# A change to a kernel

A Trainium2 kernel in Tile. Each change is traced through the code before it is run; then its result is given, and at the end why.

## The inputs

From the reference program:

~~~python
D_MODEL = 1024
BATCH = 1
SEQ = 256
DEPTH = 1
DEC_BATCH = 1
DEC_SEQ = 1024
PAST_LEN = 128
MIX_WIDTH = D_MODEL
MLA_WIDTH = MIX_WIDTH // 2
NA_WIDTH = MIX_WIDTH - MLA_WIDTH
MLA_HEADS = 8
MLA_V_DIM = MLA_WIDTH // MLA_HEADS
MLA_NOPE_DIM = 64
MLA_ROPE_DIM = 32
MLA_QK_DIM = MLA_NOPE_DIM + MLA_ROPE_DIM
Q_LORA_RANK = 384
KV_LORA_RANK = 256
ROPE_THETA = 10000.0
Q_BLOCK = 128
NA_HEADS = 8
NA_HEAD_DIM = NA_WIDTH // NA_HEADS
GRID_W = 64
NA_KH = 8
NA_KW = 16
IN_COLS = Q_LORA_RANK + KV_LORA_RANK + MLA_ROPE_DIM + 3 * NA_WIDTH
D_FF = int(math.ceil(8 * D_MODEL / 3 / 256)) * 256
EPS = 1e-6
NEG_INF = -1e30
kernel_name = "hymba_mla_natten_encoder"
_drawn_inputs = setup_inputs
def setup_inputs(seed: int = 0) -> dict:
    key = jax.random.key(seed)
    ks = jax.random.split(key, 20)
    f32 = jnp.float32
    def w(k, shape, fan_in):
        return jax.random.normal(k, shape, f32) * (fan_in ** -0.5)
    def gain(k, shape):
        return 1.0 + 0.05 * jax.random.normal(k, shape, f32)
    L = DEPTH
    return {
        "x_prompt": jax.random.normal(ks[0], (BATCH, SEQ, D_MODEL), f32),
        "x_sample": jax.random.normal(ks[1], (DEC_BATCH, DEC_SEQ, D_MODEL), f32),
        "attn_norm_g": gain(ks[2], (L, D_MODEL)),
        "w_in": w(ks[3], (L, D_MODEL, IN_COLS), D_MODEL),
        "q_norm_g": gain(ks[4], (L, Q_LORA_RANK)),
        "kv_norm_g": gain(ks[5], (L, KV_LORA_RANK)),
        "w_uq": w(ks[6], (L, Q_LORA_RANK, MLA_HEADS * MLA_QK_DIM), Q_LORA_RANK),
        "w_ukv": w(ks[7], (L, KV_LORA_RANK, MLA_HEADS * (MLA_NOPE_DIM + MLA_V_DIM)), KV_LORA_RANK),
        "na_rpb": 0.1 * jax.random.normal(ks[8], (L, NA_HEADS, 2 * NA_KH - 1, 2 * NA_KW - 1), f32),
        "mla_out_g": gain(ks[9], (L, MLA_WIDTH)),
        "na_out_g": gain(ks[10], (L, NA_WIDTH)),
        "w_o": w(ks[11], (L, MIX_WIDTH, D_MODEL), MIX_WIDTH),
        "ffn_norm_g": gain(ks[12], (L, D_MODEL)),
        "w_gate": w(ks[13], (L, D_MODEL, D_FF), D_MODEL),
        "w_up": w(ks[14], (L, D_MODEL, D_FF), D_MODEL),
        "w_down": w(ks[15], (L, D_FF, D_MODEL), D_FF),
        "final_norm_g": gain(ks[16], (D_MODEL,)),
    }
def setup_inputs(seed=0):
    import zlib
    import numpy as np
    out = dict(_drawn_inputs(seed))
    spreads = {}
    factors = {}
    for name, (base, spread) in spreads.items():
        noise = np.random.default_rng([zlib.crc32(name.encode()), seed]).standard_normal(out[name].shape)
        drawn = base * np.exp(spread * noise) if base else spread * noise
        out[name] = __import__('jax').numpy.asarray(drawn.astype(out[name].dtype))
    for name, factor in factors.items():
        out[name] = (out[name] * factor).astype(out[name].dtype)
    return out
~~~

## The kernel

This version passes the check below. Parts that the changes do not touch are left out, as marked.

~~~python
import math
from contextlib import ExitStack
import numpy as np
import concourse.bass as bass
import concourse.tile as tile
from concourse import mybir
from concourse.masks import make_identity
from concourse._compat import with_exitstack
F32 = mybir.dt.float32
F32R = mybir.dt.float32r
AF = mybir.ActivationFunctionType
ALU = mybir.AluOpType
AX = mybir.AxisListType
PSUM = bass.MemoryType.PSUM
P = 128
D = 1024
NTOK_P, NTOK_S = 256, 1024
NTOK = NTOK_P + NTOK_S
NT = NTOK // P
KC = D // P
QR, KVR, RD = 384, 256, 32
CW = QR + KVR + RD
HEADS = 8
PAIRS = HEADS // 2
DH = 64
DFF = 2816
NF = DFF // P
EPS = 1e-6
NEG = -1e30
QSCALE = 96 ** -0.5
NSCALE = 0.125
CHUNKS = ((0, 256), (256, 512), (768, 512))
@with_exitstack
def encoder_trunk(ctx: ExitStack, tc: tile.TileContext, x_tm, x_T, g_attn, w_c, w_v, w_qk,
                  g_q, g_kv, w_qn, w_qr, w_k, w_uv, rpb_s, rpb_p, g_mix, w_o, g_ffn,
                  w_gate, w_up, w_down, g_fin, cos_k, sin_k, m_int, m_edge,
                  m_prompt, y):
# ... lines 38 to 43 left out
    act_d = {m: [tc.dram_tile([P, NTOK // 2], F32, name=f"act{m}_d{f}") for f in range(NF // 2)]
             for m in range(1, 8)}
    xm_d = [tc.dram_tile([P, D], F32, name=f"xm_d{t}") for t in range(NT)]
    def pool(name, bufs=1, side=None, space=None):
        kw = {"reuse_waits": "tile"}
        if side:
            kw["side"] = side
        if space:
            kw["space"] = space
        return tc.alloc_tile_pool(name=name, bufs=bufs, **kw)
    def load(out, in_):
        nc.sync.dma_start(out=out, in_=in_)
    def store(out, in_):
        nc.scalar.dma_start(out=out, in_=in_)
    def store_p(out, in_):
        nc.gpsimd.dma_start(out=out, in_=in_)
    def store_r(out, in_):
        nc.scalar.dma_start(out=out.bitcast(F32), in_=in_.bitcast(F32))
    def load_r(out, in_):
        nc.sync.dma_start(out=out.bitcast(F32), in_=in_.bitcast(F32))
    const = pool("const")
    ctx.enter_context(tc.manual_schedule(engines={mybir.EngineType.SP}))
    ident = const.tile([P, P], F32, name="ident")
    make_identity(nc, ident)
    ones = const.tile([P, P], F32, name="ones")
    nc.vector.memset(ones, 1.0)
    mhalf = const.tile([P, 2], F32, name="mhalf")
    nc.vector.memset(mhalf, -0.5)
    def rstd_of(out, ss, n):
        w = out.shape[1]
        nc.gpsimd.tensor_scalar(out=out, in0=ss, scalar1=1.0 / n, scalar2=EPS,
                                op0=ALU.mult, op1=ALU.add)
        nc.gpsimd.tensor_tensor(out=out, in0=out, in1=mhalf[:, 0:w], op=ALU.pow)
    def split_w(hi, lo, raw):
        nc.gpsimd.tensor_scalar(out=hi, in0=raw, scalar1=1.0, scalar2=1.0, op0=ALU.mult,
                                op1=ALU.mult)
        nc.gpsimd.tensor_tensor(out=lo, in0=raw, in1=hi, op=ALU.subtract)
    def split_ps(hi, lo, ps):
        i = nc.scalar.copy(out=hi, in_=ps)
        nc.vector.tensor_sub(out=lo, in0=ps, in1=hi)
        return i.ins
    def split_ps_scaled(hi, lo, ps, s):
        nc.scalar.activation(hi, ps, AF.Copy, scale=s)
        nc.vector.scalar_tensor_tensor(out=lo, in0=ps, scalar=s, in1=hi,
                                       op0=ALU.mult, op1=ALU.subtract)
    def mm3(out, sh, sl, mh, ml, first, last, onto=False):
        kw = {"skip_group_check": True} if onto else {}
        nc.tensor.matmul(out, lhsT=sh, rhs=mh, start=first, stop=False, **kw)
        nc.tensor.matmul(out, lhsT=sh, rhs=ml, start=False, stop=False, **kw)
        return nc.tensor.matmul(out, lhsT=sl, rhs=mh, start=False, stop=last, **kw).ins
    p1 = pool("p1")
    hT_h = p1.tile([P, KC, NTOK], F32R, name="hT_h")
    hT_l = p1.tile([P, KC, NTOK], F32R, name="hT_l")
# ... lines 97 to 101 left out
    ga = p1.tile([P, KC], F32, name="ga")
    gq_b = ra.tile([P, QR + KVR], F32, name="gq_b")
    ck = ra.tile([P, NT, RD], F32, name="ck")
    sk = ra.tile([P, NT, RD], F32, name="sk")
    wr = ra.tile([P, 2, 3, 256], F32R, name="wr")
    wc, step = [], {}
    HOLD = {(0, 768): (7, 2), (1, 0): (8, 2), (1, 256): (9, 0), (1, 768): (9, 1)}
    NU = 3
    def split_g(h, l, raw, kc):
        nc.scalar.activation(h, raw, AF.Copy, scale=ga[:, kc:kc + 1])
        nc.vector.scalar_tensor_tensor(out=l, in0=raw, scalar=ga[:, kc:kc + 1], in1=h,
                                       op0=ALU.mult, op1=ALU.subtract)
    def load_wc(kc):
        nm = ("wqk_raw", "wqk_h", "wqk_l", "wqk_h", "wqk_l")
        raw = (rb.tile([P, KC, P], F32, name=nm[kc], bufs=1 if kc == 0 else 2)
               .rearrange("p a b -> p (a b)")[:, 0:CW] if kc < 5 else
               rx.tile([P, CW], F32, name="wc_raw", bufs=2))
        load(raw, w_c[kc])
        h = ra.tile([P, CW], F32R, name=f"wc_h{kc}")
        l = ra.tile([P, CW], F32R, name=f"wc_l{kc}")
        split_g(h, l, raw, kc)
        wc.append((h, l))
    def split_x(t, xT, q=None):
        ks = slice(0, KC) if q is None else slice(4 * q, 4 * q + 4)
        sl = (slice(None), ks, slice(t * P, (t + 1) * P))
        nc.scalar.copy(out=hT_h[sl], in_=xT[:, ks])
        nc.vector.tensor_sub(out=hT_l[sl], in0=xT[:, ks], in1=hT_h[sl])
    def load_half(t, xT, q):
        load(xT[:, 4 * q:4 * q + 4], x_T[t, :, 4 * q:4 * q + 4])
    def rms_x(t):
        x = rx.tile([P, D], F32, name="x", bufs=2)
        load(x, x_tm[t * P:(t + 1) * P, :])
        ss = ra.tile([P, 1], F32, name="ssx", bufs=2)
        nc.scalar.activation(x, x, AF.Square, accum_out=ss)
        r = ra.tile([P, 1], F32, name="rx", bufs=4)
        rstd_of(r, ss, D)
        return r
    def scale_x(t, xT, r):
        rm = ra.tile([P, P], F32, name="r_m", bufs=1)
        nc.gpsimd.tensor_scalar(out=rm, in0=ones, scalar1=r, scalar2=1.0, op0=ALU.mult,
                                op1=ALU.mult)
        rr = px.tile([P, P], F32, name="rr", bufs=2)
        nc.tensor.matmul(rr, lhsT=rm, rhs=ident, start=True, stop=True)
        nc.vector.tensor_mul(out=xT, in0=xT, in1=rr.unsqueeze(1).to_broadcast([P, KC, P]))
        split_x(t, xT)
    def norm_tile(t):
        xT = (rb.tile([P, KC, P], F32, name="wqk_h", bufs=2) if t in (3, 4) else
              rx.tile([P, KC, P], F32, name="xT", bufs=3))
        load(xT, x_T[t])
        scale_x(t, xT, rms_x(t))
    def latents(t, r0=None):
        ts_ = slice(t * P, (t + 1) * P)
        pq = pa.tile([P, QR], F32, name="lat", bufs=4)
        pk = pa.tile([P, QR], F32, name="lat", bufs=4)[:, 0:KVR + RD]
        for kc in range(KC):
            wh, wl = wc[kc]
            f, e = kc == 0, kc == KC - 1
            mm3(pq, hT_h[:, kc, ts_], hT_l[:, kc, ts_], wh[:, 0:QR], wl[:, 0:QR], f, e)
            mm3(pk, hT_h[:, kc, ts_], hT_l[:, kc, ts_], wh[:, QR:], wl[:, QR:], f, e)
        ss = ra.tile([P, 2], F32, name="ssc", bufs=2)
        r = ra.tile([P, 2], F32, name="rc", bufs=2)
        c = ra.tile([P, CW], F32, name="c", bufs=2)
        junk = ra.tile([P, QR], F32, name="junk")
        kr = c[:, QR + KVR:]
        t2 = ra.tile([P, RD], F32, name="kr_t", bufs=2)
# ... lines 167 to 169 left out
        else:
            nc.scalar.activation(c[:, 0:QR], pq, AF.Copy, scale=r0)
            nc.vector.tensor_scalar(out=c[:, QR:], in0=pk, scalar1=r0, scalar2=1.0,
                                    op0=ALU.mult, op1=ALU.mult)
        nc.gpsimd.tensor_tensor(out=t2[:, 0:16], in0=kr[:, 16:32], in1=sk[:, t, 0:16], op=ALU.mult)
        nc.gpsimd.tensor_tensor(out=t2[:, 16:32], in0=kr[:, 0:16], in1=sk[:, t, 16:32], op=ALU.mult)
        nc.gpsimd.tensor_tensor(out=kr, in0=kr, in1=ck[:, t], op=ALU.mult)
        nc.scalar.activation(junk, c[:, 0:QR], AF.Square, accum_out=ss[:, 0:1])
        nc.scalar.activation(junk[:, 0:KVR], c[:, QR:QR + KVR], AF.Square, accum_out=ss[:, 1:2])
        nc.gpsimd.tensor_scalar(out=r[:, 0:1], in0=ss[:, 0:1], scalar1=1.0 / QR, scalar2=EPS,
                                op0=ALU.mult, op1=ALU.add)
        nc.gpsimd.tensor_scalar(out=r[:, 1:2], in0=ss[:, 1:2], scalar1=1.0 / KVR, scalar2=EPS,
                                op0=ALU.mult, op1=ALU.add)
        nc.gpsimd.tensor_tensor(out=r, in0=r, in1=mhalf, op=ALU.pow)
        nc.vector.scalar_tensor_tensor(out=c[:, 0:QR], in0=c[:, 0:QR], scalar=r[:, 0:1],
                                       in1=gq_b[:, 0:QR], op0=ALU.mult, op1=ALU.mult)
        nc.vector.scalar_tensor_tensor(out=c[:, QR:QR + KVR], in0=c[:, QR:QR + KVR],
                                       scalar=r[:, 1:2], in1=gq_b[:, QR:],
                                       op0=ALU.mult, op1=ALU.mult)
        nc.gpsimd.tensor_tensor(out=kr, in0=kr, in1=t2, op=ALU.add)
        stg = ra.tile([P, 2, 6, P], F32R, name="stg", bufs=2)
        tq = pa.tile([P, 4, P], F32, name="trc")
# ... lines 192 to 194 left out
        tk = pa.tile([P, 4, P], F32, name="trc")
# ... lines 196 to 199 left out
        for s in range(2):
            store_r(cT_d[s, :, :, ts_].rearrange("c p t -> p c t"), stg[:, s, 0:5])
            store_r(kr_d[s, :, ts_], stg[0:RD, s, 5])
        return stg
    def load_wr():
        for c in range(3):
            raw = rx.tile([P, CW], F32, name="wc_raw", bufs=2)[:, 0:256]
            load(raw, w_qr[:, c])
            split_w(wr[:, 0, c], wr[:, 1, c], raw)
    def rope_q(t, stg):
        ts_ = slice(t * P, (t + 1) * P)
        bank = pa.tile([P, 512], F32, name="pr")
        pr = bank[:, 0:256]
# ... lines 213 to 215 left out
        t1 = ra.tile([P, HEADS, RD], F32, name="qr1", bufs=2)
        t2 = ra.tile([P, HEADS, RD], F32, name="qr2", bufs=2)
# ... lines 218 to 222 left out
        nc.vector.tensor_mul(out=t2[:, :, 16:32], in0=pv[:, :, 0:16],
                             in1=sb[:, :, 16:32].to_broadcast([P, HEADS, 16]))
        nc.gpsimd.tensor_tensor(out=t1, in0=t1, in1=t2, op=ALU.add)
        tr = bank[:, 256:].rearrange("p (g t) -> p g t", g=2)
        for g in range(2):
            step[t, 2] = nc.tensor.transpose(tr[:, g], t1[:, 4 * g:4 * g + 4].rearrange("p h d -> p (h d)"), ident).ins
        sr = ra.tile([P, 2, 2, P], F32R, name="sr", bufs=2)
        split_ps_scaled(sr[:, 0], sr[:, 1], tr, QSCALE)
        for s in range(2):
            store_r(rope_d[:, s, :, ts_].rearrange("g p t -> p g t"), sr[:, s])
    xu = [rx.tile([P, KC, P], F32, name="xT", bufs=3) for _ in range(NU)]
    load_half(0, xu[0], 0)
# ... lines 235 to 237 left out
    for kc in range(KC):
# ... lines 239 to 249 left out
    load_wr()
    for t in range(NT):
        if NU < t + 3 < NT:
            norm_tile(t + 3)
        stg = latents(t, ru[t] if t < NU else None)
        if t < NU:
            scale_x(t, xu[t], ru[t])
        if t + 3 == NT:
            rx.release()
            px.release()
# ... lines 260 to 264 left out
    def qk_weights(i):
        raw = rb.tile([P, KC, P], F32, name="wqk_raw")
        load(raw, w_qk[i])
        wh = rb.tile([P, KC, P], F32R, name="wqk_h", bufs=2)
        wl = rb.tile([P, KC, P], F32R, name="wqk_l", bufs=2)
        nc.gpsimd.tensor_tensor(out=raw, in0=raw, op=ALU.mult,
                                in1=ga.unsqueeze(2).to_broadcast([P, KC, P]))
        split_w(wh, wl, raw)
        wqk[i] = wh, wl
    def qk_ftile(i):
        wh, wl = wqk[i]
        dst = rq if (i // 2) % 2 == 0 else rc
        nm = "qk"[i % 2]
        ab = [dst.tile([P, NTOK], F32R, name=f"{nm}{x}") for x in "ab"]
        kl = dst.tile([P, NTOK], F32R, name="kl") if nm == "k" else None
        for c0, cn in CHUNKS:
            o = pj.tile([P, 512], F32, name="pj", bufs=2)[:, 0:cn]
# ... lines 282 to 288 left out
            for u in range(2):
                own, oth = slice(64 * u, 64 * u + 64), slice(64 - 64 * u, 128 - 64 * u)
                if nm == "q":
                    nc.scalar.activation(ab[u][own, sl], o[own], AF.Copy, scale=NSCALE)
                    nc.vector.scalar_tensor_tensor(out=ab[u][oth, sl], in0=o[own], scalar=NSCALE,
                                                   in1=ab[u][own, sl], op0=ALU.mult,
                                                   op1=ALU.subtract)
                else:
# ... lines 297 to 306 left out
    V = rV.tile([P, NT, 512], F32, name="V")
    rv = pool("rv", side="right")
    wv = []
    for kc in range(KC):
        raw = rv.tile([P, 512], F32, name="wv_raw", bufs=6)
        load(raw, w_v[kc])
        h = rv.tile([P, 512], F32R, name=f"wv_h{kc}")
        l = rv.tile([P, 512], F32R, name=f"wv_l{kc}")
        split_g(h, l, raw, kc)
        wv.append((h, l))
    for t in range(NT):
        ts_ = slice(t * P, (t + 1) * P)
        pv = pb.tile([P, 512], F32, name="na_t", bufs=2)
        for kc in range(KC):
            mm3(pv, hT_h[:, kc, ts_], hT_l[:, kc, ts_], wv[kc][0], wv[kc][1],
                kc == 0, kc == KC - 1)
        nc.scalar.copy(out=V[:, t], in_=pv)
# ... lines 324 to 328 left out
    mi_s = rcm.tile([P, 2, 384], F32, name="mi_s")
    mp_s = rcm.tile([P, 2, 256], F32, name="mp_s")
    load(mi_s[:, 0], m_int)
    load(mi_s[:, 1], m_edge)
    qz = [[rcm.tile([P, P], F32R, name=f"qz{hh}{n}") for n in range(2)] for hh in range(2)]
    for hh in range(2):
        for z in qz[hh]:
            nc.gpsimd.memset(z[64 - 64 * hh:128 - 64 * hh].bitcast(F32), 0.0)
    load(mp_s, m_prompt)
    def na_bias(p):
        g = rcm.tile([P, 16, 2, 24], F32, name="g_s")
# ... lines 340 to 344 left out
        if p < PAIRS - 1:
            bs = rc.tile([P, 2, 2, 384], F32, name="b_s")
            bs = [bs[:, hh] for hh in range(2)]
            bp = rc.tile([P, 2, 2, 256], F32, name="b_p")
        else:
            bs = [rb.tile([P, KC, P], F32, name="wqk_h", bufs=2).rearrange("p a b -> p (a b)")
                  [:, 0:768].rearrange("p (e n) -> p e n", e=2) for _ in range(2)]
            bp = rb.tile([P, 2, 2, 256], F32, name="wqk_raw")
        for hh in range(2):
            gv = g[:, :, hh, :].rearrange("p r (g j) -> p g r j", j=8)
            for e in range(2):
                for gg in range(3):
                    nc.gpsimd.tensor_tensor(
                        out=bs[hh][:, e, gg * P:(gg + 1) * P].rearrange("p (r j) -> p r j", j=8),
                        in0=gv[:, gg],
                        in1=mi_s[:, e, gg * P:(gg + 1) * P].rearrange("p (r j) -> p r j", j=8),
                        op=ALU.add)
        gp = rcm.tile([P, 2, 4, 2, 64], F32, name="g_p")
        lp = PAIRS * 7 * 254
        for T in range(2):
# ... lines 365 to 368 left out
            for hh in range(2):
                for u in range(2):
                    us = slice(u * P, (u + 1) * P)
                    nc.gpsimd.tensor_tensor(
                        out=bp[:, T, hh, us].rearrange("p (r c) -> p r c", r=4),
                        in0=gp[:, T, :, hh, 32 * u:32 * u + 32],
                        in1=mp_s[:, T, us].rearrange("p (r c) -> p r c", r=4), op=ALU.add)
        return bs, bp
    def na_pair(p, bs, bp):
        (qa, qb, _), (ka, kb, kl) = qk[2 * p], qk[2 * p + 1]
        units = [("s", j) for j in range(8)] + [("p", j) for j in range(2)]
        for n_unit, (kind, j) in enumerate(units):
# ... lines 381 to 389 left out
            l = rc.tile([P, 2], F32, name="na_l", bufs=3)
            nm = rc.tile([P, 2], F32, name="na_m", bufs=3)
            o = pb.tile([P, 2, DH], F32, name="na_o", bufs=2)
            for hh in range(2):
                hs = slice(64 * hh, 64 * hh + 64)
                s = pb.tile([P, 384], F32, name="na_s", bufs=2)[:, 0:n]
                qs, ks = slice(qt * P, qt * P + P), slice(k0, k0 + n)
                q, k = (qa, ka) if hh == 0 else (qb, kb)
                z = qz[hh][n_unit % 2]
                nc.gpsimd.tensor_copy(out=z[hs], in_=q[hs, qs])
                nc.tensor.matmul(s, lhsT=q[:, qs], rhs=k[:, ks], start=True, stop=False)
                nc.tensor.matmul(s, lhsT=z, rhs=kl[:, ks], start=False, stop=True)
# ... lines 402 to 409 left out
                sb = rc.tile([P, 384], F32, name="na_sb", bufs=4)[:, 0:n]
                nc.vector.tensor_tensor_reduce(out=sb, in0=s, in1=bias, scale=-1.0, scalar=3e38,
                                               op0=ALU.add, op1=ALU.min,
                                               accum_out=nm[:, hh:hh + 1])
                nc.scalar.activation(sb, sb, AF.Exp, scale=-1.0, bias=nm[:, hh:hh + 1],
                                     accum_out=l[:, hh:hh + 1])
                tp = pb.tile([P, 384], F32, name="na_t", bufs=2)[:, 0:n]
                for i in range(len(kts)):
                    nc.tensor.transpose(tp[:, i * P:(i + 1) * P], sb[:, i * P:(i + 1) * P], ident)
                pt = rc.tile([P, 384], F32, name="na_pt", bufs=3)[:, 0:n]
# ... lines 420 to 423 left out
                h = 2 * p + hh
                for i, kt in enumerate(kts):
                    nc.tensor.matmul(o[:, hh], lhsT=pt[:, i * P:(i + 1) * P],
                                     rhs=V[:, kt, h * DH:(h + 1) * DH],
                                     start=i == 0, stop=i == len(kts) - 1)
            r = rc.tile([P, 2], F32, name="na_r", bufs=3)
            nc.vector.reciprocal(r, l)
            bt = rc.tile([P, 2, DH], F32, name="na_b", bufs=4)
# ... lines 432 to 448 left out
    lstack, rslot = [], {}
    for nm in ("lc", "lw", "ke", "kp", "qp", "p2", "qA", "lv0"):
        rslot[nm] = pool(nm)
        lstack.append(rslot[nm])
    for nm in ("qC", "rp", "lv1", "ko", "qB"):
        rslot[nm] = pool(nm, side="right")
        lstack.append(rslot[nm])
    lc, lw, p2, rp = (rslot[nm] for nm in ("lc", "lw", "p2", "rp"))
    k_slot = [[rslot["k" + x].tile([P, 2, 1024], F32R, name=f"mk{i}{x}") for i in range(2)]
              for x in "eo"]
    q_slot = [[rslot["q" + x].tile([P, 2, 512], F32R, name=f"mq{i}{x}") for i in range(2)]
              for x in "ABC"]
    qp_slot = [rslot["qp"].tile([P, 2, 256], F32R, name=f"mqp{i}") for i in range(2)]
    kp_slot = [rslot["kp"].tile([P, 2, 256], F32R, name=f"mkp{i}") for i in range(2)]
# ... lines 463 to 466 left out
    def s_tile(which=None):
        i = s_count[0] % 2 if which is None else which
        s_count[0] = i + 1
        return (ppa, ppb)[i].tile([P, 1024], F32, name=f"S{i}")
    def small_w(src, n):
        raw = lw.tile([P, 512], F32, name="w2_raw", bufs=2)
        rv_ = raw[:, 0:n * P].rearrange("p (a b) -> p a b", b=P)
        load(rv_, src)
        w = lw.tile([P, 2, 3, P], F32R, name="w2", bufs=3)
        split_w(w[:, 0, 0:n], w[:, 1, 0:n], rv_)
        return w
    cT = [[None] * 5 for _ in range(2)]
    def load_cT(a, b, s):
        x = lc.tile([P, b - a, NTOK], F32R, name=f"cT{s}{a}")
        load_r(x, cT_d[s, a:b].rearrange("c p t -> p c t"))
        for c in range(a, b):
            cT[s][c] = x[:, c - a]
    vt, wv2 = {}, []
    def make_V():
        for t in list(range(2, NT)) + [0, 1]:
            ts_ = slice(t * P, (t + 1) * P)
            pv = pp.tile([P, 512], F32, name="o", bufs=2)
            for c in range(2):
                mm3(pv, cT[0][3 + c][:, ts_], cT[1][3 + c][:, ts_], wv2[c][:, 0], wv2[c][:, 1],
                    c == 0, c == 1)
            v = rslot[f"lv{t % 2}"].tile([P, HEADS, 2, DH], F32R, name=f"v{t}")
# ... lines 493 to 497 left out
    def zero_spare(x, i):
        rows = x[96:128] if i == 0 else x[0:32]
        for s in range(2):
            for a in range(0, x.shape[-1], min(512, x.shape[-1])):
                nc.gpsimd.memset(rows[:, s, a:a + min(512, x.shape[-1])].bitcast(F32), 0.0)
    def q_tile(p, i, ch):
        x = qp_slot[i] if ch == 0 else q_slot[(2 * p + ch - 1) % 3][i]
        r0, hrow = 64 - 32 * i, 32 * ((2 * p + i) % 4)
        a, n = CHUNKS[ch]
        load_r(x[r0:r0 + 32],
               rope_d[p // 2, :, hrow:hrow + 32, a:a + n].rearrange("s p t -> p s t"))
        return x
    def k_tile(p, i, ch):
        x = kp_slot[i] if ch == 0 else k_slot[p % 2][i]
        r0 = 64 - 32 * i
        a, n = ((0, 256), (256, 1024))[ch]
        if p < 2 and (ch == 1 or p == 0):
            load_r(x[r0:r0 + 32], kr_d[:, :, a:a + n].rearrange("s p t -> p s t"))
            zero_spare(x, i)
        return x
    def put_q(x, i, ps):
        rs = slice(64 * i, 64 * i + 64)
        split_ps_scaled(x[rs, 0], x[rs, 1], ps[rs], QSCALE)
    def passes(outs, w, c0, nk):
        for k in range(nk):
            for n, (i, m) in enumerate(((0, 0), (0, 1), (1, 0))):
                for o, a, w_ in outs:
                    nc.tensor.matmul(o, lhsT=w[:, i, k], rhs=cT[m][c0 + k][:, a:a + w_],
                                     start=k == 0 and n == 0, stop=k == nk - 1 and n == 2)
    def project_first():
# ... lines 528 to 531 left out
        K = [[k_tile(0, i, ch) for ch in range(2)] for i in range(2)]
        for s in range(2):
            load_cT(0, 3, s)
        for c in range(2):
            raw = lw.tile([P, 512], F32, name="w2_raw", bufs=2)
            load(raw, w_uv[c])
            wt = q_slot[2][c]
            split_w(wt[:, 0], wt[:, 1], raw)
            wv2.append(wt)
        Q = [[q_tile(0, i, ch) for ch in range(2)] for i in range(2)]
        for i in range(2):
# ... lines 543 to 560 left out
        return Q, K, wq
    cur = project_first()
    def project(w, c0, nk, parts=(0, 1, 2)):
        pS = s_tile()
        pP = pp.tile([P, 512], F32, name="o", bufs=2)[:, 0:256] if 0 in parts else None
        outs = [(pP, 0, 256), (pS[:, 0:512], 256, 512), (pS[:, 512:], 768, 512)]
        passes([outs[i] for i in parts], w, c0, nk)
        return pP, pS
    def project_pair(p):
        wq = small_w(w_qn[p], 3)
        wk = small_w(w_k[p], 2)
        K = [[k_tile(p, i, ch) for ch in range(2)] for i in range(2)]
        Q = [[q_tile(p, i, ch) for ch in range(2)] for i in range(2)]
# ... lines 574 to 584 left out
    def project_rest(p, Q, wq):
        for i in range(2):
            Q[i].append(q_tile(p, i, 2))
        _, pS = project(wq, 0, 3, (2,))
        for i in range(2):
            put_q(Q[i][2], i, pS[:, 512:])
    def attend(p, Q, K, c_lo, c_hi, sample, between=None):
# ... lines 592 to 597 left out
        for c in range(c_lo, c_hi):
            at = p2.tile([P, 2, P], F32, name="at", bufs=2)
            for i in range(2):
# ... lines 601 to 603 left out
                l = p2.tile([P, 2], F32, name="ml", bufs=3)
                nm = p2.tile([P, 2], F32, name="mm", bufs=3)
                if sample:
                    pt = [[rp.tile([P, 4, 256], F32R, name="PT", bufs=6) for _ in range(ngrp)]
                          for _ in range(2)]
                else:
                    both = rp.tile([P, 2, 2, 256], F32R, name="PT", bufs=6)
                    pt = [[both[:, 0]], [both[:, 1]]]
                for u in range(2):
                    us = slice(u * P, (u + 1) * P)
                    qs = slice(q0 + u * P, q0 + (u + 1) * P)
                    S = s_tile()[:, 0:ntok]
                    for a in range(0, ntok, step):
                        mm3(S[:, a:a + step], q[:, 0, qs], q[:, 1, qs],
                            k[:, 0, a:a + step], k[:, 1, a:a + step], True, True)
                    nc.vector.reduce_max(out=nm[:, u:u + 1], in_=S, axis=AX.X, negate=True)
                    ex = p2.tile([P, 1024], F32, name="ex", bufs=2)[:, 0:ntok]
                    nc.scalar.activation(ex, S, AF.Exp, bias=nm[:, u:u + 1], scale=1.0,
                                         accum_out=l[:, u:u + 1])
                    for g in range(ngrp):
                        tp = pp.tile([P, 4, P], F32, name="tp", bufs=2)[:, 0:gk]
# ... lines 625 to 631 left out
                oT = pp.tile([P, 512], F32, name="o", bufs=2)[:, 0:256]
# ... lines 633 to 639 left out
                os_ = p2.tile([P, 256], F32, name="os", bufs=2)
                last_os[0] = nc.scalar.copy(out=os_, in_=oT).ins
                op = pp.tile([P, 512], F32, name="o", bufs=2)[:, 0:256]
# ... lines 643 to 645 left out
                ob = p2.tile([P, 2, 2, DH], F32, name="ob", bufs=2)
                nc.scalar.copy(out=ob.rearrange("p u s d -> p (u s d)"), in_=op)
                r = p2.tile([P, 2], F32, name="mr", bufs=3)
                nc.vector.reciprocal(r, l)
                nc.gpsimd.tensor_tensor(out=ob[:, :, 0], in0=ob[:, :, 0], in1=ob[:, :, 1],
                                        op=ALU.add)
                nc.gpsimd.tensor_tensor(out=at[:, :, i * DH:(i + 1) * DH], in0=ob[:, :, 0],
                                        in1=r.unsqueeze(2).to_broadcast([P, 2, DH]),
                                        op=ALU.mult)
            row = base + c * 256
            store(a_d[row:row + 256, p * P:(p + 1) * P].rearrange("(u t) f -> t u f", u=2), at)
    for p in range(PAIRS):
        attend(p, cur[0], cur[1], 0, 1, True, make_V if p == 0 else None)
        if p == 0:
            project_rest(0, cur[0], cur[2])
        attend(p, cur[0], cur[1], 0, 1, False)
        nxt = project_pair(p + 1) if p + 1 < PAIRS else None
        attend(p, cur[0], cur[1], 1, 2, True)
        if nxt:
            project_rest(p + 1, nxt[0], nxt[2])
        attend(p, cur[0], cur[1], 2, 4, True)
        cur = nxt
    for x in reversed(lstack):
        x.release()
    ppb.release()
    pp.release()
    ppa.release()
    NQ = NTOK // 2
    NS = NQ // 2
    rS = pool("rS", side="right")
    rY = pool("rY", side="right")
    rA = pool("rA", side="right")
    rB = pool("rB", side="right")
    S = {}
    for m in (1, 2):
        x = rS.tile([P, 2, 4, NQ], F32R, name=f"S{m}")
        S[m] = [x[:, 0], x[:, 1]]
    R = {b: (rA if b[0] == "1" else rB).tile([P, 4, NQ], F32, name="zA" if b[0] == "1" else "zB",
                                             bufs=2) for b in ("11", "12", "21", "22")}
    rw, rt0, rm, rt1, rxm = r3 = [pool(nm) for nm in ("r3w", "r3t0", "r3m", "r3t1", "r3x")]
    po = pool("po", space=PSUM, side="right")
    gm = rm.tile([P, KC], F32, name="gm")
    gf = rm.tile([P, KC], F32, name="gf")
    load(gm, g_mix)
    load(gf, g_ffn)
    wo = []
    for kc in range(KC):
        raw = rm.tile([P, D], F32, name="m", bufs=3)
        load(raw, w_o[kc])
        wt = rw.tile([P, 2, D], F32R, name=f"wo{kc}")
        nc.gpsimd.tensor_scalar(out=raw, in0=raw, scalar1=gm[:, kc:kc + 1], scalar2=1.0,
                                op0=ALU.mult, op1=ALU.mult)
        split_w(wt[:, 0], wt[:, 1], raw)
        wo.append(wt)
    def mix_in(t):
        ts_ = slice(t * P, (t + 1) * P)
        mx = rm.tile([P, D], F32, name="m", bufs=3)
        load(mx[:, 0:512], a_d[ts_, :])
        load(mx[:, 512:], b_d[ts_, :])
        x = rxm.tile([P, D], F32, name="x", bufs=2)
        load(x, x_tm[ts_, :])
        mn = rm.tile([P, D], F32, name="m", bufs=3)
        ss = rm.tile([P, 2], F32, name="ssm", bufs=2)
        r = rm.tile([P, 2], F32, name="rm", bufs=2)
        for i in range(2):
            hs = slice(i * 512, (i + 1) * 512)
            nc.scalar.activation(mn[:, hs], mx[:, hs], AF.Square, accum_out=ss[:, i:i + 1])
        rstd_of(r, ss, 512)
        for i in range(2):
            hs = slice(i * 512, (i + 1) * 512)
            nc.gpsimd.tensor_scalar(out=mn[:, hs], in0=mx[:, hs], scalar1=r[:, i:i + 1],
                                    scalar2=1.0, op0=ALU.mult, op1=ALU.mult)
        mT = (rt1 if t % 2 else rt0).tile([P, 2, KC, P], F32R, name=f"mT{t % 2}")
        for q in range(2):
            tr = po.tile([P, 4, P], F32, name="trm", bufs=1)
            for i in range(4):
                kc = 4 * q + i
                nc.tensor.transpose(tr[:, i], mn[:, kc * P:(kc + 1) * P], ident)
            last_split[0] = split_ps(mT[:, 0, 4 * q:4 * q + 4], mT[:, 1, 4 * q:4 * q + 4], tr)
        return mT, x
    def out_proj(t, mT, x):
        for hf in range(2):
            hs = slice(hf * 512, (hf + 1) * 512)
            ps = po.tile([P, 512], F32, name="po", bufs=2)
            for kc in range(KC):
                last = mm3(ps, mT[:, 0, kc], mT[:, 1, kc], wo[kc][:, 0, hs], wo[kc][:, 1, hs],
                           kc == 0, kc == KC - 1)
            nc.vector.tensor_add(out=x[:, hs], in0=ps, in1=x[:, hs])
        return last
    def ffn_in(t, x):
        h2 = rm.tile([P, D], F32, name="m", bufs=3)
        ss = rm.tile([P, 1], F32, name="ssh", bufs=2)
        r = rm.tile([P, 1], F32, name="rh", bufs=2)
        nc.scalar.activation(h2, x, AF.Square, accum_out=ss)
        store(xm_d[t], x)
        rstd_of(r, ss, D)
        nc.vector.tensor_scalar(out=h2, in0=x, scalar1=r, scalar2=1.0, op0=ALU.mult,
                                op1=ALU.mult)
        c0 = (t % 5) * P
        cs = slice(c0, c0 + P)
        tr = []
        for q in range(2):
            tr.append(po.tile([P, 4, P], F32, name="trm" if t >= NT - 2 and q else "trh", bufs=1))
            for i in range(4):
                kc = 4 * q + i
                nc.tensor.transpose(tr[q][:, i], h2[:, kc * P:(kc + 1) * P], ident)
            o = R[f"{q + 1}{t // 5 + 1}"]
            if q == 0:
                nc.vector.tensor_mul(out=o[:, :, cs], in0=tr[q],
                                     in1=gf[:, 0:4].unsqueeze(2).to_broadcast([P, 4, P]))
            else:
                for i in range(4):
                    nc.scalar.activation(o[:, i, cs], tr[q][:, i], AF.Copy,
                                         scale=gf[:, 4 + i:5 + i])
        if t < 5:
            split_S(1, cs)
            split_S(2, cs)
            return
        nm = ("A21", "A22", "sum", "sum", "A12")[t - 5]
        T2[t - 5] = rY.tile([P, 4, P], F32, name=nm, bufs=2 if nm == "sum" else 1)
        eng = nc.vector if t == NT - 1 else nc.gpsimd
        difference(eng, R["11"][:, :, cs], R["12"][:, :, cs], R["11"][:, :, cs])
        difference(eng, T2[t - 5], R["22"][:, :, cs], R["11"][:, :, cs])
        if t < NT - 2:
            differences(eng, t)
    def difference(eng, out, a, b):
        eng.tensor_tensor(out=out, in0=a, in1=b, op=ALU.subtract)
    def differences(eng, t):
        cs = slice((t % 5) * P, (t % 5 + 1) * P)
        difference(eng, R["12"][:, :, cs], R["22"][:, :, cs], R["12"][:, :, cs])
        difference(eng, R["21"][:, :, cs], R["21"][:, :, cs], T2[t - 5])
    SRC = {1: R["11"], 2: R["21"], 7: R["12"], 4: R["21"], 5: R["11"], 3: R["22"]}
    T2 = {}
    def split_S(m, cs, src=None):
        src = SRC[m][:, :, cs] if src is None else src
        i0 = nc.scalar.copy(out=S[m][0][:, :, cs], in_=src)
        i1 = nc.vector.tensor_sub(out=S[m][1][:, :, cs], in0=src, in1=S[m][0][:, :, cs])
        return i0.ins, i1.ins
    def split_A(raw):
        hi = rY.tile([P, 4, P], F32R, name="wc", bufs=6)
        lo = rY.tile([P, 4, P], F32R, name="wc", bufs=6)
        i0 = nc.scalar.copy(out=hi, in_=raw)
        i1 = nc.gpsimd.tensor_tensor(out=lo, in0=raw, in1=hi, op=ALU.subtract)
        return hi, lo, i0.ins, i1.ins
    def load_A(i, fp, b, out=None):
        if out is None:
            out = rY.tile([P, 4, P], F32, name=f"A{b}", bufs=2 if b == "11" else 1)
        load(out, src[i][fp, int(b[0]) - 1, int(b[1]) - 1])
        return out
    def sum_A(out, a, b, op=ALU.subtract):
        nc.gpsimd.tensor_tensor(out=out, in0=a, in1=b, op=op)
    def operand(A, m, s2=None, s4=None):
        if m == 6:
            A["s1"] = rY.tile([P, 4, P], F32, name="sum", bufs=2)
            A["s2"] = rY.tile([P, 4, P], F32, name="sum", bufs=2) if s2 is None else s2
            sum_A(A["s1"], A["21"], A["22"], ALU.add)
            sum_A(A["s2"], A["s1"], A["11"])
            w = split_A(A["s2"])
            if s4:
                A["s4"] = rY.tile([P, 4, P], F32, name=s4)
            else:
                A["s4"] = A["s2"]
            sum_A(A["s4"], A["12"], A["s2"])
            return w
        if m == 7:
            sum_A(A["21"], A["11"], A["21"])
        return split_A(A[{1: "11", 2: "12", 7: "21", 4: "22", 5: "s1", 3: "s4"}[m]])
    src = (w_gate, w_up)
    pm = [pool("pm0", space=PSUM)]
    cur = mix_in(0)
    A0, w0 = ({}, {}), {}
    for t in range(NT):
        with tc.issue_after(last_split[0]):
            nxt = mix_in(t + 1) if t + 1 < NT else None
        if t == 6:
            for m, i, b in ((1, 0, "11"), (2, 0, "12"), (1, 1, "11")):
                A0[i][b] = load_A(i, 0, b)
                w0[m, i] = operand(A0[i], m)
        if t == 7:
            A0[1]["12"] = load_A(1, 0, "12")
        last_mm = out_proj(t, *cur)
        ffn_in(t, cur[1])
        cur = nxt
    for x in reversed(r3):
        x.release()
    po.release()
    pm.append(pool("pm1", space=PSUM, side="right"))
    SEQ = (1, 2, 6, 7, 4, 5, 3)
    CHAIN = {2: 1, 4: 7, 3: 5}
    M_OUT = {1: ((0, 1), None), 2: ((0, 0), None), 6: ((0, 1), (0, 1)), 7: ((1, 1), (0, 1)),
             4: ((1, 0), (0, 1)), 5: ((1, 1), (1, 1)), 3: ((0, 1), (0, 1))}
    DONE = {2: (0, 0), 4: (1, 0), 5: (1, 1), 3: (0, 1)}
    l4 = [pool("l4a"), pool("l4z"), pool("l4b")]
    def product(C, w, m, s, held, bank=None, hold=None):
        bank = s if bank is None else bank
        if m not in CHAIN:
            held[s] = pm[bank].tile([P, 512], F32, name=f"M{bank}", bufs=4)[:, 0:NS]
        ps = held[s]
        cs = slice(s * NS, (s + 1) * NS)
        for kc in range(4):
            mm3(ps, w[0][:, kc], w[1][:, kc], S[m][0][:, kc, cs], S[m][1][:, kc, cs],
                kc == 0 and m not in CHAIN, kc == 3, m in CHAIN)
        o, a = [x and C[:, x[0], x[1] * NQ + s * NS:x[1] * NQ + (s + 1) * NS] for x in M_OUT[m]]
        if a is None:
            with ExitStack() as es:
                if hold is not None:
                    es.enter_context(tc.issue_after(hold))
                nc.scalar.copy(out=o, in_=ps)
        else:
            nc.vector.tensor_add(out=o, in0=ps, in1=a)
    ACT_OP = {3: ("11",), 4: ("22",), 2: ("21", ALU.add, "22"), 7: ("12", ALU.subtract, "22"),
              1: ("11", ALU.add, "22"), 6: ("21", ALU.subtract, "11"),
              5: ("11", ALU.add, "12")}
    AFTER = {4: (3, 5), 5: (4, 7, 1), 3: (2, 6)}
    INTO = {2: "21", 1: "22", 5: "12"}
# ... lines 861 to 869 left out
        def block(X, b):
            T, fi = int(b[0]) - 1, int(b[1]) - 1
            return X[:, fi, T * NQ:(T + 1) * NQ]
# ... lines 873 to 879 left out
    def build_S(m, after):
        pl, nm = {6: (l4[0], "S6"), 3: (rA, "zA")}.get(m, (l4[2], f"S{m}"))
        S[m] = [pl.tile([P, 4, NQ], F32R, name=nm, bufs=2) for x in "hl"]
        cuts = [(slice(n * P, (n + 1) * P), T2[n]) for n in range(5)] if m == 6 else [
            (slice(s * NS, (s + 1) * NS), None) for s in range(2)]
        for cs, from_ in cuts:
            with ExitStack() as es:
                for ins in after:
                    es.enter_context(tc.issue_after(ins))
                after = split_S(m, cs, from_)
        return after
    def split_f(o, raw):
        nc.scalar.copy(out=o[:, 0], in_=raw)
        nc.vector.tensor_sub(out=o[:, 1], in0=raw, in1=o[:, 0])
    NH = NF // 2
    EARLY = 4
    ops, w_ring, a_ring = {}, [], []
    def down_first():
        ring = rS.tile([P, 5, 2, 512], F32R, name="S1")
        w_ring.extend(ring[:, n] for n in range(5))
        ring = rS.tile([P, 4, 2, NQ], F32R, name="S2")
        a_ring.extend(ring[:, n] for n in range(4))
        z = rB.tile([P, 4, NQ], F32, name="zB", bufs=2)
        for f in range(EARLY):
            nm = ("A11", "A12", "A11", "A21")[f]
            raw = rY.tile([P, 4, P], F32, name=nm,
                          bufs=2 if nm == "A11" else 1).rearrange("p a b -> p (a b)")
            load(raw, w_down[2 * f + 1 + NF])
            load(z[:, f], act_d[5][f])
# ... lines 909 to 911 left out
    with tc.issue_after(build_S(6, ())[1]):
        for t in (NT - 2, NT - 1):
            differences(nc.vector, t)
    for fp in range(NF // 2):
        zp, zn = (rB, "zB") if fp % 2 else (l4[1], "z")
        G, U = C = [zp.tile([P, 2, NTOK], F32, name=zn, bufs=2) for _ in range(2)]
        held = ({}, {})
        if fp == 0:
            spare = [l4[2].tile([P, 4, NQ], F32R, name="S5", bufs=2).bitcast(F32)
                     .rearrange("p a b -> p (a b)").rearrange("p (n a b) -> p n a b", n=5, b=P)
                     for _ in range(2)]
            at = [spare[n // 5][:, n % 5] for n in range(8)]
            for n, (b, i) in enumerate((("21", 0), ("22", 0), ("21", 1), ("22", 1), ("12", 0),
                                        ("12", 1))):
                A0[i][b] = load_A(i, 0, b, at[n]) if b != "12" or i == 0 else A0[i][b]
            hold = None
            for i, m in ((0, 1), (0, 2), (1, 1), (1, 2)):
# ... lines 929 to 934 left out
                for s in range(2):
                    with tc.issue_after(last_mm):
                        product(C[i], w0[m, i], m, s, held[i], 0, hold)
            w6.append(operand(A0[1], 6, at[7], "A22"))
            for n, m in enumerate(SEQ[2:]):
                w = w6 if m == 6 else [operand(A0[i], m) for i in range(2)]
                if m != 3:
# ... lines 942 to 949 left out
        else:
            for i in range(2):
                A = {b: load_A(i, fp, b) for b in ("11", "12", "21", "22")}
# ... lines 953 to 966 left out
    NLAST = 5
    l5x, l5r = l5 = [pool("l5x"), pool("l5r")]
    r5a, r5b = r5 = [pool(nm, side="right") for nm in ("r5a", "r5b")]
    pd = pool("pd", space=PSUM)
    xs, wraw = {}, {}
    gl_b = r5a.tile([P, D], F32, name="gl_b")
    halves = r5a.tile([P, 5], F32, name="halves")
    a_ring.append(r5b.tile([P, 2, NQ], F32R, name="ah"))
    B_OP = {1: ("11", ALU.add, "22"), 3: ("12", ALU.subtract, "22"), 6: ("11", ALU.add, "12"),
            5: ("22",), 2: ("11",), 4: ("21", ALU.subtract, "11"), 7: ("21", ALU.add, "22")}
    def load_w(m, f):
# ... lines 978 to 981 left out
        if ("t", dh, f) not in wraw:
            pl = l5r if dh == 1 and f < NH - 1 else r5a
            wraw["t", dh, f] = pl.tile([P, 2, 512], F32, name=f"w{dh}_{f}")
        t = wraw["t", dh, f]
        ks = sorted(int(b[0]) - 1 for b in bs if int(b[1]) - 1 == dh)
        at = 2 * f + NF * dh
# ... lines 988 to 993 left out
    def load_a(m, f):
        araw[m, f] = r5b.tile([P, NQ], F32, name="as", bufs=4)
        load(araw[m, f], act_d[m][f])
    def act_operand(m, f):
        h = a_ring[steps.index((m, f)) % 5]
        split_f(h, araw.pop((m, f)))
        return h
    def w_operand(m, f):
        src = [wraw[b, f] for b in B_OP[m] if isinstance(b, str)]
        raw = src[0]
        if len(src) == 2:
            raw = r5b.tile([P, 512], F32, name="ws", bufs=2)
            nc.vector.tensor_tensor(out=raw, in0=src[0], in1=src[1], op=B_OP[m][1])
        w = w_ring[steps.index((m, f)) % 5]
        split_f(w, raw)
        return w
    def put(m, t, ps):
        for b, sign in D_OUT[m]:
            T, hf = int(b[0]) - 1, int(b[1]) - 1
            o = xs[5 * T + t][:, hf * 512:(hf + 1) * 512]
            if sign == 1:
                nc.vector.tensor_add(out=o, in0=ps, in1=o)
            else:
                nc.vector.tensor_sub(out=o, in0=o, in1=ps)
    def final(n):
        x = xs[n]
        yo = r5a.tile([P, D], F32, name="yo", bufs=2)
        ss = r5a.tile([P, 1], F32, name="ssy", bufs=3)
        r = r5a.tile([P, 1], F32, name="ry", bufs=3)
        nc.scalar.activation(yo, x, AF.Square, accum_out=ss)
        rstd_of(r, ss, D)
        nc.vector.scalar_tensor_tensor(out=yo, in0=x, scalar=r, in1=gl_b,
                                       op0=ALU.mult, op1=ALU.mult)
        store(y[n * P:(n + 1) * P, :], yo)
    def prepare(n, junk):
        x, half = xs[n], halves[:, n:n + 1]
        nc.scalar.activation(junk, x[:, 512:], AF.Square, accum_out=half)
        nc.gpsimd.tensor_tensor(out=x[:, 512:], in0=x[:, 512:], in1=gl_b[:, 512:], op=ALU.mult)
    def final_half(n):
        x, half = xs[n], halves[:, n:n + 1]
        yo = l5r.tile([P, 2, 512], F32, name=f"w1_{n}").rearrange("p a b -> p (a b)")
        ss = r5a.tile([P, 1], F32, name="ssy", bufs=3)
        r = r5a.tile([P, 1], F32, name="ry", bufs=3)
        nc.scalar.activation(yo[:, 0:512], x[:, 0:512], AF.Square, accum_out=ss)
        nc.gpsimd.tensor_tensor(out=ss, in0=ss, in1=half, op=ALU.add)
        rstd_of(r, ss, D)
        nc.vector.scalar_tensor_tensor(out=yo[:, 0:512], in0=x[:, 0:512], scalar=r,
                                       in1=gl_b[:, 0:512], op0=ALU.mult, op1=ALU.mult)
        nc.scalar.activation(yo[:, 512:], x[:, 512:], AF.Copy, scale=r)
        load(y[n * P:(n + 1) * P, 0:512], yo[:, 0:512])
        store(y[n * P:(n + 1) * P, 512:], yo[:, 512:])
    D_OUT = {1: (("11", 1), ("22", 1)), 2: (("21", 1), ("22", -1)), 3: (("12", 1), ("22", 1)),
# ... lines 1046 to 1048 left out
    AHEAD, LOADED = 2, 6
    steps = [(m, f) for m in SEQ2 for f in range(NH)]
    def fetch(m, f):
        if (m, f) not in ops:
            ops[m, f] = act_operand(m, f), w_operand(m, f)
    def bring(m, f):
# ... lines 1055 to 1060 left out
        at = 6 if m == 5 else 2
        if at <= f < at + 5 and m in (5, 3, 1):
            n = f - at + (0 if m == 5 else 5)
            if m != 1:
                xs[n] = l5x.tile([P, D], F32, name="x5", bufs=10)
# ... lines 1066 to 1073 left out
    for i, (m, f) in enumerate(steps):
# ... lines 1075 to 1078 left out
        if f == 0:
            ps = [pd.tile([P, 512], F32, name="d", bufs=8) for _ in range(5)]
# ... lines 1081 to 1083 left out
        for t in range(5):
            ts_ = slice(t * P, (t + 1) * P)
            for g in group:
                h, w = ops[m, g]
                mm3(ps[t], h[:, 0, ts_], h[:, 1, ts_], w[:, 0], w[:, 1], g == 0, g == NH - 1)
            if f == NH - 1:
                put(m, t, ps[t])
# ... lines 1091 to 1103 left out
def _order():
    p = np.arange(NTOK_P).reshape(4, 2, 32).transpose(1, 0, 2).reshape(-1)
    s = np.arange(NTOK_S).reshape(16, 8, 8).transpose(1, 0, 2).reshape(-1)
    return p, s
def _constants():
# ... lines 1109 to 1115 left out
    out = {
        "cos_k": c2.reshape(NT, P, RD).transpose(1, 0, 2),
        "sin_k": s2.reshape(NT, P, RD).transpose(1, 0, 2),
    }
    r, i = np.arange(16), np.arange(8)
# ... lines 1121 to 1129 left out
    kc = ((np.arange(256) // P) * 32 + np.arange(256) % 32).reshape(1, 1, 256)
# ... lines 1131 to 1133 left out
def _layout(inp):
# ... lines 1135 to 1139 left out
    f = {}
    f["x_tm"] = np.concatenate([a["x_prompt"][0][po], a["x_sample"][0][so]], axis=0)
    f["x_T"] = f["x_tm"].reshape(NT, P, KC, P).transpose(0, 3, 2, 1)
    f["g_attn"] = a["attn_norm_g"][0].reshape(KC, P).T
    f["w_c"] = w_in[:, :CW].reshape(KC, P, CW)
# ... lines 1145 to 1158 left out
    f["g_mix"] = np.concatenate([a["mla_out_g"][0], a["na_out_g"][0]]).reshape(KC, P).T
    f["w_o"] = a["w_o"][0].reshape(KC, P, D)
    f["g_ffn"] = a["ffn_norm_g"][0].reshape(KC, P).T
    f["w_gate"] = a["w_gate"][0].reshape(2, 4, P, NF // 2, 2, P).transpose(3, 4, 0, 2, 1, 5)
# ... lines 1163 to 1167 left out
_ORDER = ["x_tm", "x_T", "g_attn", "w_c", "w_v", "w_qk", "g_q", "g_kv", "w_qn", "w_qr", "w_k", "w_uv",
          "rpb_s", "rpb_p", "g_mix", "w_o", "g_ffn", "w_gate", "w_up", "w_down", "g_fin",
          "cos_k", "sin_k", "m_int", "m_edge", "m_prompt"]
def kernel(**inputs):
# ... lines 1172 to 1176 left out
    for name in _ORDER:
        arrays[f"in_{name}_dram"] = f[name]
        args.append(nc.dram_tensor(f"in_{name}_dram", f[name].shape,
                                   mybir.dt.from_np(f[name].dtype), kind="ExternalInput").ap())
    args.append(nc.dram_tensor("out_0_dram", (NTOK, D), F32, kind="ExternalOutput").ap())
# ... lines 1182 to 1192 left out
~~~

## The check

Each version is built for the chip and then run in the instruction-level simulator with its race detector on. The run must end, and the outputs must be finite and agree with the reference within bounds. A version can fail by a data race, a semaphore race, a deadlock, NaN or inf, wrong values, a read of memory that it has not written, or a refusal by the build. The simulator fills memory that was never written with NaN and refuses most reads of bytes that still belong to an earlier tile. Tile gives a tile its slot at its first write; tiles of one tag take their slots in the order in which the code first writes them, while other ready work may be reordered; a deadlock over slots is found when the kernel is built. The race detector takes semaphore waits and drains, with what follows from them, as order. Queue order serves between TensorE's matmuls and transposes, except in the row-tile case below; on another engine it does not order a compute instruction's write after an earlier compute instruction's read, whatever the distance. It also counts as data races, when nothing orders them, two engines on one PSUM bank and 32-partition quadrant, reads included; two matmuls from different row tiles of one tiling mode into one bank and quadrant; and two Pool instructions in which different Q7 cores both read or both write the same 16 partitions, the cores being counted from each operand's start partition. A wait on an engine's compute instruction covers its earlier compute instructions. Most reads of SBUF or PSUM bytes last written under another tensor's name are refused, padding included.

## Change 1, to the kernel above

~~~diff
--- before.py
+++ after.py
@@ -689,21 +689,21 @@
     load(gm, g_mix)
     load(gf, g_ffn)
     wo = []
-    for kc in range(KC):
-        raw = rm.tile([P, D], F32, name="m", bufs=3)
-        load(raw, w_o[kc])
-        wt = rw.tile([P, 2, D], F32R, name=f"wo{kc}")
-        nc.gpsimd.tensor_scalar(out=raw, in0=raw, scalar1=gm[:, kc:kc + 1], scalar2=1.0,
-                                op0=ALU.mult, op1=ALU.mult)
-        split_w(wt[:, 0], wt[:, 1], raw)
-        wo.append(wt)
+    def load_wo(n, pl, nm):
+        raws = pl.tile([P, 2, D], F32, name=nm)
+        load(raws, w_o[2 * n:2 * n + 2].rearrange("n p d -> p n d"))
+        for j in range(2):
+            kc, raw = 2 * n + j, raws[:, j]
+            nc.gpsimd.tensor_scalar(out=raw, in0=raw, scalar1=gm[:, kc:kc + 1], scalar2=1.0,
+                                    op0=ALU.mult, op1=ALU.mult)
+            wt = rw.tile([P, 2, D], F32R, name=f"wo{kc}")
+            split_w(wt[:, 0], wt[:, 1], raw)
+            wo.append(wt)
     def mix_in(t):
         ts_ = slice(t * P, (t + 1) * P)
         mx = rm.tile([P, D], F32, name="m", bufs=3)
         load(mx[:, 0:512], a_d[ts_, :])
         load(mx[:, 512:], b_d[ts_, :])
-        x = rxm.tile([P, D], F32, name="x", bufs=2)
-        load(x, x_tm[ts_, :])
         mn = rm.tile([P, D], F32, name="m", bufs=3)
         ss = rm.tile([P, 2], F32, name="ssm", bufs=2)
         r = rm.tile([P, 2], F32, name="rm", bufs=2)
@@ -722,7 +722,11 @@
                 kc = 4 * q + i
                 nc.tensor.transpose(tr[:, i], mn[:, kc * P:(kc + 1) * P], ident)
             last_split[0] = split_ps(mT[:, 0, 4 * q:4 * q + 4], mT[:, 1, 4 * q:4 * q + 4], tr)
-        return mT, x
+        return mT
+    def load_x(t):
+        x = rxm.tile([P, D], F32, name="x", bufs=2)
+        load(x, x_tm[t * P:(t + 1) * P, :])
+        return x
     def out_proj(t, mT, x):
         for hf in range(2):
             hs = slice(hf * 512, (hf + 1) * 512)
@@ -813,6 +817,8 @@
     src = (w_gate, w_up)
     pm = [pool("pm0", space=PSUM)]
     cur = mix_in(0)
+    for n, (pl, nm) in enumerate(((rw, "wo6"), (rw, "wo7"), (rw, "wo6"), (rt0, "mT0"))):
+        load_wo(n, pl, nm)
     A0, w0 = ({}, {}), {}
     for t in range(NT):
         with tc.issue_after(last_split[0]):
@@ -823,8 +829,9 @@
                 w0[m, i] = operand(A0[i], m)
         if t == 7:
             A0[1]["12"] = load_A(1, 0, "12")
-        last_mm = out_proj(t, *cur)
-        ffn_in(t, cur[1])
+        x = load_x(t)
+        last_mm = out_proj(t, cur, x)
+        ffn_in(t, x)
         cur = nxt
     for x in reversed(r3):
         x.release()
~~~

### Trace

1. The diff, hunk by hunk.
   - Hunk 1: the eight `w_o` loads through tag "m" of `rm` (bufs=3) become `load_wo(n, pl, nm)`. It stages two K-chunks in a `[P, 2, D]` F32 tile of a caller-given pool and tag, scales each half on Pool, and splits into `wo{kc}` of `rw`. The `x` load leaves `mix_in`.
   - Hunk 2: `mix_in` returns only `mT`. A new `load_x(t)` writes tag "x" of `rxm` (bufs=2).
   - Hunk 3: after `cur = mix_in(0)`, four `load_wo` calls run with (rw, "wo6"), (rw, "wo7"), (rw, "wo6"), (rt0, "mT0").
   - Hunk 4: the loop calls `load_x(t)` after `mix_in(t + 1)`, then `out_proj(t, cur, x)` and `ffn_in(t, x)`.

2. Shapes and operands of `load_wo`. `f["w_o"]` is `(KC, P, D)`, so `w_o[2 * n:2 * n + 2]` is `[2, 128, 1024]`. Rearranged as "n p d -> p n d" it is `[128, 2, 1024]`, which matches `raws`. On the SBUF side dim 0 is the partitions and the later dims stay in the row, so the DMA addresses it correctly. `raw = raws[:, j]` is `[128, 1024]` and `gm[:, kc:kc + 1]` is the same pointer scalar as before. The Pool operands are all SBUF, which is legal since only PSUM is barred to that engine. For n = 0..3, kc = 2n + j runs 0..7 and `wo` is appended in that order, so `wo[kc]` keeps its meaning.

3. Space. A staging tile takes 2 * 1024 * 4 = 8192 bytes per partition. `wo{kc}` is `[P, 2, D]` F32R, 8192 bytes. `mT0` is `[P, 2, KC, P]`, 2 * 8 * 128 * 4 = 8192 bytes. No tag grows, and no new tag appears.

4. Tags wo6 and wo7 of `rw`, one slot each, because `pool(nm)` takes bufs=1 and the calls give no other count. First writes on wo6 in code order: raws of n=0, raws of n=2, then the real `wo6` at n=3, j=0. Does n=2 wait on something later than itself? Raws 0 is read only by the scale and `split_w` of kc 0 and 1, which write `wo0` and `wo1`, tags with fresh slots. So raws 0 is released by Pool work that needs only its load and `gm`. Raws 2 then loads, feeds kc 4 and 5 into `wo4` and `wo5`, and is released. On wo7 the order is raws 1, then the real `wo7`; raws 1 feeds `wo2` and `wo3`. These chains run forward and end.

5. The fourth call, `load_wo(3, rt0, "mT0")`. Who owns the mT0 slot at that time? `cur = mix_in(0)` comes just before, and there `mT = (rt1 if t % 2 else rt0).tile([P, 2, KC, P], F32R, name=f"mT{t % 2}")` with t = 0 picks `rt0`, name "mT0". It is first written by `split_ps(mT[:, 0, ...], mT[:, 1, ...], tr)` inside `mix_in(0)`. So the tag's first writes run in code order: mT of t=0, raws of n=3, then mT of t=2.

6. When is mT of t=0 given back? Its readers are the matmuls of `out_proj(0, cur, x)`: `mm3(ps, mT[:, 0, kc], mT[:, 1, kc], wo[kc][:, 0, hs], wo[kc][:, 1, hs], ...)` for kc 0..7 and both halves. The slot is free only after the last of these, hf = 1, kc = 7. With one slot, the load of raws 3 must wait for all sixteen `mm3` groups.

7. What do those groups need? At hf = 0, kc = 6 the moving operand is `wo[6]`, written by `split_w(wt[:, 0], wt[:, 1], raw)` with `raw = raws[:, 0]` of n = 3. That raw is written by `load(raws, w_o[6:8] ...)`, the very load that waits. At kc = 7 the same holds through `raws[:, 1]`. The circle is: load of raws 3 -> release of mT(0) -> matmul kc = 6 of `out_proj(0)` -> `split_w` of kc 6 -> load of raws 3. No reordering breaks it, since each link is a data or slot dependency.

8. Could a second slot or the other order open it? The tile in `mix_in` names no bufs, nor does `pl.tile([P, 2, D], F32, name=nm)`, and `pool` passes `bufs=1`. Could raws 3 be written before mT(0)? Tiles of one tag are first written in code order, and `cur = mix_in(0)` stands before the loop. Had raws 3 gone first there would be no circle, but the order is fixed.

9. The SP queue adds to it. `tc.manual_schedule(engines={SP})` covers the engine of `load`, and the loads of `mix_in(1)` and `load_x(0)` stand behind the load of raws 3. Even without them the circle of step 7 is closed.

10. The moved `x`. Is x(t) written before its readers? `load_x(t)` precedes `out_proj(t, cur, x)`, whose `tensor_add` reads x, and `ffn_in(t, x)`. For t = 0, 1 the two slots are fresh; for t = 2 the load waits on the readers of x(0), the last of which are in `ffn_in(0)`, earlier in the code. At t = 9, x(9) waits on x(7). Its place behind the mx loads of t + 1 is harmless: tag "m" runs mx0, mn0, mx1, mn1, h2_0, mx2, and mx2 takes the place of mx1, which needs no x to be released.

11. Removed waits. The eight raws on tag "m" are gone, so `mix_in(0)` gets fresh slots there; the three slots now go to mx0, mn0 and mx1. `gm` and `gf` are still loaded first. Nothing printed relied on the old raws for order.

12. Weighing. Steps 2, 3, 4, 10 and 11 leave no fault in the printed lines. Step 7 gives a closed circle that holds on every schedule and is met at the first output tile, before any value could be wrong. A slot deadlock is found when the kernel is built, and it counts as a deadlock. The forecast is that the version fails by deadlock on the mT0 slot.

Verdict before the run: it deadlocks (chance of passing: 3 in 100).

### Result

The version deadlocked.

~~~text
DeadlockException: Deadlock detected!
Tile mT0_8095 (needed by I-8096, InstDMACopy from kernel.py::55) is waiting for a slot of tag 'mT0' (without tag= or offset=, a tile's tag is its name) of pool 'r3t0' (bufs=1); all of that tag's slots are held by mT0_8050.
If the tiles on a line above must be live at the same time, raise bufs= for their tag or give some of them another tag.
  line 1189, in kernel: with tile.TileContext(nc, schedule_with_timeline_sim=True) as tc:
~~~

## Trying a fix

Step 7 found this fault. mT0_8095, needed by the InstDMACopy I-8096, is the staging tile of n = 3; mT0_8050, holding the only slot of tag mT0 in r3t0, is the tile of mix_in(0). Its staging tile must leave that slot.

~~~diff
--- before.py
+++ after.py
@@ -818,5 +818,5 @@
     pm = [pool("pm0", space=PSUM)]
     cur = mix_in(0)
-    for n, (pl, nm) in enumerate(((rw, "wo6"), (rw, "wo7"), (rw, "wo6"), (rt0, "mT0"))):
+    for n, (pl, nm) in enumerate(((rw, "wo6"), (rw, "wo7"), (rw, "wo6"), (rt1, "mT1"))):
         load_wo(n, pl, nm)
     A0, w0 = ({}, {}), {}
~~~

On tag mT1 the staging tile of n = 3 is written before mix_in(1) runs, so its slot is fresh, and mT(1) waits only for the Pool splits of kc 6 and 7. Those need the load and the last uses of the staging tiles on wo6 and wo7, not any matmul. The tile stays at 8192 bytes, so space is unchanged. The remaining risk is a queue-order wait in lines left out, which looks small. Chance of passing: 92 in 100.

The patched version passed the check.

The run confirms that the patch cures the slot deadlock; the patched version was not run on a chip. "Its staging tile must leave that slot" is too strong: by step 8, writing it before mT(0) would also serve. "mT(1) waits only for the Pool splits" holds for the slot alone, since its split also waits for the transposes. Given up is an overlap of those splits with the first write of mT(1).

## Why change 1 failed

The rule joins two points: a tile holds its slot until its last use, and, as "The check" says, tiles of one tag are first written in code order. A load that borrows a single slot therefore cannot feed work that the slot's current tile needs before its release. The kernel before the change staged `raw` in tag `m` of `rm`, with three slots and away from `mT0`.

On a chip. The build stops while the instructions are being ordered, so no program exists and nothing reaches a chip.

The trace in hindsight. The forecast was right. Steps 5 to 7 decided it. One detail is short: step 6 names the matmuls as the readers of mT(0), but the `tensor_sub` in `split_ps` also reads its `hi` half. The matmuls need the result of that instruction as well, so the release still comes after them. The counts hold on recounting: 2 * 1024 * 4 = 8192 bytes for the staging tile, for `wo{kc}` and for `mT0`; two halves times eight chunks give sixteen `mm3` calls. `mT1` has the shape of `mT0`, so the borrowed slot is large enough in the patched version too. The moved `load_x` of step 10 stands unchanged there, and the patched version passed.

To carry over. When a staging load borrows the single slot of another tile's tag, list the tag's first writes in code order and check that no use of the earlier tile needs, directly or through other work, data that the staging load brings in.
